# Output stores of the batched x·yᵀ kernel gathered on the sync queue, with the matching end-of-kernel handling

A Trainium2 kernel in Tile, reviewed for correctness before it was run.

## The reference

~~~python
import numpy as np
def setup_inputs():
    batch, n_heads, seq_t, seq_s, channels = 8, 12, 512, 512, 64
    return {
        "x": np.random.randn(batch, n_heads, seq_t, channels).astype(np.float32),
        "y": np.random.randn(batch, n_heads, seq_s, channels).astype(np.float32),
    }
def reference(x: np.ndarray, y: np.ndarray) -> np.ndarray:
    return np.einsum('bhtc,bhsc->bhts', x, y).astype(np.float32)
import numpy as _np_drawn
_drawn = setup_inputs
def setup_inputs():
    _np_drawn.random.seed(105514959)
    return _drawn()
~~~

## The kernel before

This version passed the check below.

~~~python
from contextlib import ExitStack
import concourse.bass as bass
import concourse.tile as tile
from concourse import bass_utils, mybir
from concourse._compat import with_exitstack
@with_exitstack
def kernel_body(
    ctx: ExitStack,
    tc: tile.TileContext,
    x: bass.AP,
    y: bass.AP,
    out: bass.AP,
):
    nc = tc.nc
    B, H, T, C = x.shape
    _, _, S, _ = y.shape
    P = 128
    G = 16
    Q = P // G
    R = T // Q
    NG = B * H // G
    NH = 2 * NG
    V = G // 4
    K = 8
    E = R // K
    D = 32
    SLOTS = 5
    fp32 = mybir.dt.float32
    bf16 = mybir.dt.bfloat16
    u32 = mybir.dt.uint32
    COPY = mybir.ActivationFunctionType.Copy
    assert C == 2 * D and S == T and R == 2 * D and Q * V == D
    xv = x.rearrange("b h t c -> (b h t c)").rearrange("(g p n) -> g p n", p=P, n=R * C)
    yv = y.rearrange("b h t c -> (b h t c)").rearrange("(g p n) -> g p n", p=P, n=R * C)
    ov = out.rearrange("b h t s -> (b h t s)").rearrange(
        "(o u h q n) -> o h q u n", u=2, h=V, q=Q * E, n=K * S
    )
    def buffer(name, width, dtype):
        return nc.alloc_sbuf_tensor(name, [P, width], dtype)[:, :]
    slots = [buffer(f"slot{i}", K * S, fp32) for i in range(SLOTS)]
    xks = [buffer(f"xk{i}", R * C, bf16) for i in range(NG - 1)]
    ybs = [[buffer(f"yb{h}{i}", R // 2 * D, u32) for i in range(NG - 1 + h)] for h in range(2)]
    xbs = [buffer(f"xb{half}", K * E * D, u32) for half in range(2)]
    xTs = [buffer(f"xT{i}", K * D * E, u32) for i in range(2)]
    yTs = [buffer(f"yT{i}", D * R // 2, u32) for i in range(2)]
    pms = [nc.alloc_psum_tensor(f"pm{i}", [P, 4, S], fp32)[:, :, :] for i in range(2)]
    engines = {"act": nc.scalar, "dve": nc.vector, "pool": nc.gpsimd, "pe": nc.tensor, "sp": nc.sync}
    sems, ticks, snaps, writer, readers = {}, {}, {}, {}, {}
    known, own = {e: {} for e in engines}, {e: {} for e in engines}
    def need(name, points, told=True):
        best = {}
        for p, v in points:
            if known[name].get(p, 0) < v:
                best[p] = max(best.get(p, 0), v)
        for p, v in list(best.items()):
            if any(snaps[q, w].get(p, 0) >= v for q, w in best.items() if q != p):
                del best[p]
        for p, v in best.items():
            if told:
                engines[name].wait_ge(sems[p], v)
            known[name][p] = v
            for q, w in snaps[p, v].items():
                known[name][q] = max(known[name].get(q, 0), w)
    def promise(name, reads, writes):
        points = [writer[r] for r in (*reads, *writes) if r in writer]
        points += [v for w in writes for v in readers.get(w, ())]
        if name == "pool" and name in ticks:
            points.append((name, ticks[name]))
        return points
    def record(name, p, step, reads, writes, queue=False):
        at = (p, ticks.get(p, 0) + step)
        ticks[p] = at[1]
        if not queue:
            own[name][p] = at[1]
        snaps[at] = {**known[name], **own[name], p: at[1]}
        for r in reads:
            readers.setdefault(r, []).append(at)
        for w in writes:
            writer[w], readers[w] = at, []
    def signal(p):
        if p not in sems:
            sems[p] = nc.alloc_semaphore(p)
        return sems[p]
    def emit(name, make, reads=(), writes=(), dma=None, by=None, step=1):
        need(name, promise(name, reads, writes))
        p = by or name
        if dma is not None:
            p, step = f"dma{dma}", 16
        make().then_inc(signal(p), step)
        record(name, p, step, reads, writes, dma is not None)
    made_slots, loaded, later, late = [], {}, [], (V * NH - V - 1, V * NH - 1)
    in_front = ["dve", "pool", "dve", "act"]
    def copy(name, dst, src, reads, writes, by=None):
        emit(
            name,
            lambda: nc.scalar.activation(dst, src, COPY)
            if name == "act"
            else engines[name].tensor_copy(dst, src),
            reads,
            writes,
            by=by,
        )
    def both(i):
        return [("slot", i, 0), ("slot", i, 1)]
    def slot():
        made_slots.append(len(made_slots) % SLOTS)
        return made_slots[-1]
    def load(n):
        i = loaded[n] = slot()
        emit(
            "sp",
            lambda: nc.sync.dma_start(slots[i], (yv if n % 2 else xv)[n // 2]),
            writes=both(i),
            dma=i,
        )
    def compress(n):
        i = loaded.pop(n)
        g = n // 2
        if n % 2 == 0:
            xk = g % (NG - 1)
            copy("act", xks[xk], slots[i], both(i), [("xk", xk)])
            return
        ys = slots[i].rearrange("p (r c) -> p r c", c=C)
        for half in range(2):
            b = g % (NG - 1 + half)
            yv2 = ybs[half][b].bitcast(bf16).rearrange("p (j c w) -> p j w c", j=R // 2, w=2)
            for ch in range(2):
                copy(
                    in_front[2 * half + ch],
                    yv2[ch * 64:(ch + 1) * 64],
                    ys[half * 64:(half + 1) * 64, :, ch * D:(ch + 1) * D].rearrange(
                        "p (j w) c -> p j w c", w=2
                    ),
                    both(i),
                    [("yb", half, b, ch)],
                )
    def mix(i, name, part):
        g, half = divmod(i, 2)
        ch, u = divmod(part, 2)
        lo = half * 64 + u * D
        xk = g % (NG - 1)
        xv2 = xbs[half].bitcast(bf16).rearrange("p (k e c u) -> p k e c u", k=K, e=E, u=2)
        copy(
            name,
            xv2[part * D:(part + 1) * D, :, :, :, u],
            xks[xk].rearrange("p (e k c) -> p k e c", e=E, k=K)[lo:lo + D, :, :, ch * D:(ch + 1) * D],
            [("xk", xk)],
            [("xb", half, part)],
        )
    def transposes(i):
        g, half = divmod(i, 2)
        b = g % (NG - 1 + half)
        emit(
            "dve",
            lambda: nc.vector.transpose(
                xTs[half].rearrange("p (k r e) -> p k e r", k=K, e=E),
                xbs[half].rearrange("p (k e c) -> p k e c", k=K, e=E),
            ),
            [("xb", half, part) for part in range(4)],
            [("xT", half)],
        )
        emit(
            "dve",
            lambda: nc.vector.transpose(
                yTs[half].rearrange("p (r j) -> p j r", r=D),
                ybs[half][b].rearrange("p (j c) -> p j c", c=D),
            ),
            [("yb", half, b, ch) for ch in range(2)],
            [("yT", half)],
            by="made",
            step=V,
        )
    def products(half, h, k):
        xT = xTs[half].bitcast(bf16).rearrange("p (k h m) -> p k h m", k=K, h=V)
        yT = yTs[half].bitcast(bf16)
        for j in range(4):
            last = nc.tensor.matmul(
                pms[k // 4][:, j, :], xT[:, k + j, h, :], yT[:, h * S:(h + 1) * S],
                start=True, stop=True,
            )
        return last
    def all_products():
        for p in range(2):
            nc.tensor.nop().then_inc(signal(f"free{p}"), 1)
        with nc.Fori(1, V * NH + 1, 2 * V, engines=[nc.tensor.engine]) as first:
            for half in range(2):
                for h in range(V):
                    at = half * V + h
                    if h == 0:
                        nc.tensor.wait_ge(sems["made"], first + (half * V + V - 1))
                    for p in range(2):
                        nc.tensor.wait_ge(sems[f"free{p}"], first + at)
                        products(half, h, 4 * p).then_inc(signal("pe"), 1)
    def by_act(o):
        return o % 3 == 2 or o >= V * NH - V
    def store(o, s):
        i, h = divmod(o, V)
        name = "act" if by_act(o) else "sp"
        emit(
            name,
            lambda: engines[name].dma_start(ov[i, h], slots[s]),
            reads=both(s),
            dma=s,
        )
    def result(o, s):
        ot = slots[s].rearrange("p (r s) -> p r s", s=S)
        for k in range(0, K, 4):
            pm = k // 4
            half = o // V % 2
            reads, writes = [("xT", half), ("yT", half)], [("pm", pm)]
            signal("pe")
            need("pe", promise("pe", reads, writes), told=False)
            record("pe", "pe", 1, reads, writes)
            copy(
                "dve" if o in late else "act", ot[:, k:k + 4, :], pms[pm],
                [("pm", pm)], [("slot", s, pm)], by=f"free{pm}",
            )
            if k == 0:
                while later:
                    store(*later.pop())
        if by_act(o):
            later.append((o, s))
        else:
            store(o, s)
    def prepare(i):
        if i < NH:
            transposes(i)
        if i + 1 < NH:
            for part in range(4):
                mix(i + 1, "dve", part)
    with tc.tile_critical():
        for n in range(SLOTS):
            load(n)
    tc.close()
    tc.compile()
    for p in range(2):
        ticks[f"free{p}"] = 1
    for half, name in enumerate(("dve", "pool")):
        emit(
            name,
            lambda: engines[name].memset(xbs[half], 0.0),
            writes=[("xb", half, part) for part in range(4)],
        )
    front = []
    for n in range(2 * NG):
        if n == 11:
            result(3, slot())
        compress(n)
        mix(n // 4, "pool", n % 4)
        if n == 4:
            transposes(0)
        if n < 5:
            load(n + SLOTS)
        elif n in (6, 8):
            load(n // 2 + 7)
        elif n < 10:
            front.append(slot())
        if n > 7 and n < 11:
            result(n - 8, front[n - 8])
        if n == 9:
            transposes(1)
    prepare(2)
    for o in range(V, V * NH):
        result(o, slot())
        if o % V == V - 1:
            prepare(o // V + 2)
    store(*later.pop())
    emit("act", nc.scalar.nop)
    all_products()
    last = f"dma{made_slots[-1]}"
    others = [p for p in sems if p != last]
    need("pool", [(p, ticks[p]) for p in others])
    for p in others:
        nc.gpsimd.sem_clear(sems[p])
    need("pool", [(last, ticks[last])])
    nc.gpsimd.sem_clear(sems[last])
_INS = ['x', 'y']
_OUTS = [((8, 12, 512, 512), 'float32')]
def kernel(**inputs):
    import numpy as _np
    import concourse.bacc as _bacc
    import concourse.tile as _tile
    from concourse import mybir as _mybir
    from concourse.bass_utils import run_bass_kernel_spmd as _run
    nc = _bacc.Bacc("TRN2", target_bir_lowering=False, num_devices=1)
    arrays, args = {}, []
    for name in _INS:
        a = _np.ascontiguousarray(inputs[name])
        if a.dtype.kind in "iu":
            a = a.astype(_np.int64)
        arrays[f"in_{name}_dram"] = a
        args.append(nc.dram_tensor(f"in_{name}_dram", a.shape, _mybir.dt.from_np(a.dtype), kind="ExternalInput").ap())
    for i, (shape, dtype) in enumerate(_OUTS):
        dt = _mybir.dt.from_np(_np.dtype(dtype))
        args.append(nc.dram_tensor(f"out_{i}_dram", shape, dt, kind="ExternalOutput").ap())
    with _tile.TileContext(nc) as tc:
        kernel_body(tc, *args)
    r = _run(nc, [arrays], core_ids=[0])
    got = tuple(r.results[0][f"out_{i}_dram"] for i in range(len(_OUTS)))
    return got[0]
~~~

## The change

The kernel computes 48 output blocks of `[128, 8*512]` fp32 through five shared SBUF slots, with hand-tracked semaphores. This version issues every result store from SP as soon as both PSUM halves are copied. That removes the split between the ACT and SP queues and the list of delayed ACT stores. ACT evacuates every block except the last, which goes to DVE, and the trailing ACT nop goes because ACT no longer issues stores.

~~~diff
--- before.py
+++ after.py
@@ -87,9 +87,9 @@
         if dma is not None:
             p, step = f"dma{dma}", 16
         make().then_inc(signal(p), step)
         record(name, p, step, reads, writes, dma is not None)
-    made_slots, loaded, later, late = [], {}, [], (V * NH - V - 1, V * NH - 1)
+    made_slots, loaded = [], {}
     in_front = ["dve", "pool", "dve", "act"]
     def copy(name, dst, src, reads, writes, by=None):
         emit(
             name,
@@ -190,19 +190,11 @@
                         nc.tensor.wait_ge(sems["made"], first + (half * V + V - 1))
                     for p in range(2):
                         nc.tensor.wait_ge(sems[f"free{p}"], first + at)
                         products(half, h, 4 * p).then_inc(signal("pe"), 1)
-    def by_act(o):
-        return o % 3 == 2 or o >= V * NH - V
     def store(o, s):
         i, h = divmod(o, V)
-        name = "act" if by_act(o) else "sp"
-        emit(
-            name,
-            lambda: engines[name].dma_start(ov[i, h], slots[s]),
-            reads=both(s),
-            dma=s,
-        )
+        emit("sp", lambda: nc.sync.dma_start(ov[i, h], slots[s]), reads=both(s), dma=s)
     def result(o, s):
         ot = slots[s].rearrange("p (r s) -> p r s", s=S)
         for k in range(0, K, 4):
             pm = k // 4
@@ -211,18 +203,12 @@
             signal("pe")
             need("pe", promise("pe", reads, writes), told=False)
             record("pe", "pe", 1, reads, writes)
             copy(
-                "dve" if o in late else "act", ot[:, k:k + 4, :], pms[pm],
+                "dve" if o == V * NH - 1 else "act", ot[:, k:k + 4, :], pms[pm],
                 [("pm", pm)], [("slot", s, pm)], by=f"free{pm}",
             )
-            if k == 0:
-                while later:
-                    store(*later.pop())
-        if by_act(o):
-            later.append((o, s))
-        else:
-            store(o, s)
+        store(o, s)
     def prepare(i):
         if i < NH:
             transposes(i)
         if i + 1 < NH:
@@ -263,10 +249,8 @@
     for o in range(V, V * NH):
         result(o, slot())
         if o % V == V - 1:
             prepare(o // V + 2)
-    store(*later.pop())
-    emit("act", nc.scalar.nop)
     all_products()
     last = f"dma{made_slots[-1]}"
     others = [p for p in sems if p != last]
     need("pool", [(p, ticks[p]) for p in others])
~~~

## The check

The check is the build for the chip, then a run in the instruction-level simulator with its race detector on. The run must end, and the outputs must be finite and agree with the reference within bounds. The ways it can end:

A. it passes
B. a data race: two accesses to the same memory (SBUF, PSUM or DRAM) that nothing orders, a PSUM bank conflict among them
C. a semaphore race: a wait that different increments can meet, or an increment or clear that is not ordered with a wait and can change what the wait sees
D. deadlock or hang: instructions wait on each other for ever, whether the build finds the cycle, the simulator stops, or the run times out
E. NaN or inf turns up in an output or on the way
F. wrong values: finite, but they differ from the reference by more than the check allows
G. a read of memory that was never written or still holds another tile's data, or an access out of bounds
H. the build refuses the kernel: no space, an operand or instruction that the hardware rules do not allow, or a check of the builder such as low-precision accumulation
I. the chip stops the program with an error

## The review, before the run

**Store data.** `store` reads `both(s)`, whose writers are `free0` and `free1` at count o+2. One engine makes both copies of a block, so the `free1` snapshot already covers `free0`, and `need` emits one SP wait, `free1 >= o+2`. The next writer of that slot waits for `dma{s}`. Ordered.

**SP queue order.** The last load, `load(11)`, is emitted at n = 8, before `result(0, ...)` in the same trip. Every store therefore sits behind all loads, in rising o. ACT's copy for block o needs only a DMA already ahead of it in SP's queue. No cycle.

**PSUM.** `pms[0]` and `pms[1]` are four banks each. PE rewrites one only after `wait_ge(sems[f"free{p}"], first + at)`. Near the end, ACT may read `pms[1]` for block 46 while DVE reads `pms[0]` for block 47; these are different banks. Moving block 43 from DVE to ACT adds no overlap.

**Counts on `free{p}`.** There is one PE nop and 48 copies, so the final value is 49. PE's largest wait is 41+7 = 48. ACT supplies counts 2 to 48 and DVE supplies 49. DVE's copy follows a PE product that itself waited for 48, so the two engines' increments are ordered.

**`made` and `pe`.** `made` rises by V = 4 for each of 12 transposes, and PE waits for 4, 8, …, 48. `pe` ends at 96. Both are unchanged.

**DMA semaphores.** One transfer is in flight per slot, and each adds 16. Safe.

**Shapes, dtypes, numerics, uninitialised reads.** The arithmetic, layouts and memsets are untouched. The issuing engine of some stores and the copier of block 43 differ.

**End-of-kernel clears: the least trusted place.** `last` is the DMA semaphore of block 47's slot. Pool first runs `need("pool", [(p, ticks[p]) for p in others])` and clears every other semaphore, `free1` included. Only afterwards does it wait for `last`.

The engines that wait on these semaphores compare as follows:
- PE's last `free1` wait precedes `pe` = 96, which precedes DVE's final copy and `free1` = 49. Ordered before the clear.
- DVE's last `pe` wait precedes that same increment. Ordered.
- ACT's last wait precedes its block 46 copy, which raises `free1` to 48. Ordered through PE and DVE.
- SP issues store 46, then waits for `free1 >= 49`, then issues store 47. The only thing SP signals after that wait is `last`.

Pool's first `need` covers `free1 >= 49` and the DMAs of blocks 43 to 46. SP issued all of those before its final wait, so none of them shows that the wait has passed. DVE's increment to 49 releases SP and Pool independently, and Pool may then execute `sem_clear(sems["free1"])` with SP's wait still pending. If the clear came first, SP would never see 49 and store 47 would never issue.

The old version closed this gap. Its last four stores were on ACT, and `emit("act", nc.scalar.nop)` raised `act` after ACT's wait for block 47, so Pool's wait on `act` ordered the clear. Its last SP wait, for block 43, was covered by that block's DMA, which is in `others`. The new version moves the final wait to SP and has no equivalent signal.

In simulated time the clear probably comes late. Block 46's 2 MiB store takes several microseconds, so SP has likely passed its wait by then. An actual hang or wrong data is therefore unlikely. A detector that demands an ordering edge should still report the `free1` clear against SP's wait. A pass would need the detector to ignore clears, or to judge only by the observed order.

Chances: A 15%, B 2%, C 78%, D 2%, E 0.5%, F 1%, G 0.5%, H 0.5%, I 0.5%.

Forecast: C.

## The result

The version failed with a semaphore race.

~~~text
SemaphoreRace: Pool (I-756) clears semaphore 111:free1 from 49 to 0 and is not ordered after SP (I-635)'s wait for it >= 49, which this update can make false again: on hardware the wait may pass before that, after it, or never.
~~~

## The repair

A later version passed the same check. Against the failing version:

~~~diff
--- before.py
+++ after.py
@@ -250,6 +250,7 @@
         result(o, slot())
         if o % V == V - 1:
             prepare(o // V + 2)
+    emit("sp", nc.sync.nop)
     all_products()
     last = f"dma{made_slots[-1]}"
     others = [p for p in sems if p != last]
~~~

## Why

The kernel ends with Pool clearing its semaphores. `others` holds every semaphore except `last`, the DMA semaphore of the final block's slot. Pool runs `need("pool", [(p, ticks[p]) for p in others])` and clears all of those. Only then does it wait for `last` and clear that. `free1` is in the first group, so it is cleared before Pool has waited for the final store.

**Where 49 comes from.** With V = 4 and NH = 12 there are 48 blocks, numbered 0 to 47. `ticks["free1"]` starts at 1 for PE's nop and rises by one per block, so block o leaves it at o + 2. Block 47 gives 49, the value in the message.

**SP's wait.** `store(47, s)` reads both halves of the slot, written at `free0` = 49 and `free1` = 49. DVE made both copies, and the snapshot of the second contains the first. `need` therefore drops `free0`, and SP waits for `free1` >= 49 alone. After that wait SP issues the store, which raises `last`, and does nothing more.

**Why the clear is unordered.** Pool's first group of waits contains `free1` >= 49 and the DMA semaphores of blocks 43 to 46. The last five blocks use five different slots, so none of those is `last`. SP issued those four stores before its wait for 49, so their completion proves nothing about that wait. DVE's increment to 49 lets SP and Pool proceed independently. The one event that follows SP's wait is the rise of `last`, and Pool looks at that after clearing `free1`. This is the pair that the tool reports.

**What the change removed.** Before it, `by_act(47)` was true, so ACT made the final wait for `free1` >= 49. The line `emit("act", nc.scalar.nop)` then raised `act`, and Pool waited for that before clearing. SP's last wait belonged to block 43, and that store's own DMA semaphore was in `others`. The change moved the final wait to SP and gave SP no counterpart to the nop. Keeping the ACT nop would not have helped, because it says nothing about SP.

**The repair.** `emit("sp", nc.sync.nop)` adds a semaphore `sp`, raised by an instruction that follows SP's wait and the store in SP's stream. `record` stores SP's `known`, with `free1` = 49, as the snapshot of `sp` = 1. The line stands before `others` is built, so Pool waits for `sp` and later clears it. By the code, `need` then drops Pool's own `free1` wait, since the `sp` snapshot implies it. The edge runs from DVE's increment through SP's wait and the nop to Pool's clear.

This is a cure. The PSUM page of the Trainium skill warns that a nop's increment does not show that earlier engine work has completed. Here it need only show that SP's sequencer has passed a wait. Completion of the store is still covered by the wait on `last`.

Moving the wait for `last` ahead of all the clears should also order them, since the store is issued after SP's wait (not run).

The copy of block 43 on ACT and the removal of `later` have no part in the fault; both remain in the passing version.

## On a chip

It could do harm: if Pool's clear landed before SP's sequencer had seen 49, SP would wait for ever, block 47 would never be stored, and Pool would hang on `last`. This rests on the code, on the tool's words "after it, or never", and on the architecture page of the Trainium skill, by which engines run separate instruction streams synchronised only by semaphores. How often the timing would allow it is not shown; Pool must also get through its other waits and any clears ahead of `free1`.

## The review in hindsight

The review was right, and named the exact pair: Pool's clear of `free1` against SP's wait for 49. The deciding step was to list, for each engine, its last wait and the signal that follows it. For SP that ended in "The only thing SP signals after that wait is `last`", set beside the fact that Pool waits for `last` only after the other clears.

Comparing with the old ending settled it. The review saw that the ACT nop had ordered ACT's wait for block 47, and that block 43's DMA had covered SP's last wait. It also kept the likely timing apart from the missing edge, and did not take a probably late clear for an ordered one. No real flaw stands out.

## What to carry to other kernels

When work moves from one engine to another, find each engine's last wait again and check that some later signal from that same engine reaches whoever clears the semaphore before the clear; here `last` reached Pool only after it. A clearer's own wait for the same value does not order it after the other waiters: one increment releases both. A nop that looks idle at the end of a stream may be the only proof that a wait has passed, so when its engine loses the last wait, check that the engine that gains it raises a later signal that the clearer awaits before the clear.
